# Input layer norm and low-rank projection start-up in the front stage: first token tile moved to the scalar engine, transposes, weight split and vector-engine order rearranged

A Trainium2 kernel in raw Bass, reviewed for correctness before it was run.

## The reference

~~~python
import math
import jax, jax.numpy as jnp
from jax import lax
import numpy as np
D_MODEL = 2048
BATCH = 1
SEQ = 256
DEPTH = 1
N_META = 16
RWKV_HEAD = 64
RWKV_HEADS = D_MODEL // RWKV_HEAD
RWKV_DIM = RWKV_HEADS * RWKV_HEAD
DECAY_LORA = 96
ICL_LORA = 96
GATE_LORA = 256
DECAY_SCALE = math.exp(-0.5)
GN_EPS = 64e-5
POOL_WINDOWS = (2, 4, 8, 16)
POOL_GROUPS = len(POOL_WINDOWS)
POOL_DIM = D_MODEL // 2
POOL_GROUP_DIM = POOL_DIM // POOL_GROUPS
N_BRANCHES = 2
RWKV_SPLITS = (RWKV_DIM, RWKV_DIM, RWKV_DIM, DECAY_LORA, ICL_LORA, GATE_LORA)
RWKV_COLS = sum(RWKV_SPLITS)
IN_COLS = RWKV_COLS + POOL_DIM + N_BRANCHES * D_MODEL
PEER_HEADS = 8
PEER_TOPK = 16
N_KEYS = 128
N_EXPERTS = N_KEYS * N_KEYS
PEER_KEY_DIM = 256
PEER_HALF = PEER_KEY_DIM // 2
PEER_BLOCK = 128
DN_ALPHA = (2.0 * DEPTH) ** 0.25
DN_BETA = (8.0 * DEPTH) ** -0.25
LN_EPS = 1e-5
kernel_name = 'hybrid_rwkv7_pool_peer_deepnorm'
def layer_norm(x, g, b):
    xf = x.astype(jnp.float32)
    mu = jnp.mean(xf, axis=-1, keepdims=True)
    var = jnp.mean(jnp.square(xf - mu), axis=-1, keepdims=True)
    return ((xf - mu) * lax.rsqrt(var + LN_EPS) * g + b).astype(x.dtype)
def token_shift(u):
    return jnp.pad(u[:, :-1], ((0, 0), (1, 0), (0, 0)))
def rwkv7_scan(r, w, k, v, kk, a):
    def step(S, inp):
        r_t, w_t, k_t, v_t, kk_t, a_t = inp
        sa = jnp.einsum('bhij,bhj->bhi', S, -kk_t)
        S = (S * w_t[:, :, None, :]
             + sa[..., None] * (kk_t * a_t)[:, :, None, :]
             + v_t[..., None] * k_t[:, :, None, :])
        y_t = jnp.einsum('bhij,bhj->bhi', S, r_t)
        return S, y_t
    B, T, H, N = r.shape
    xs = tuple(jnp.moveaxis(z, 1, 0) for z in (r, w, k, v, kk, a))
    S0 = jnp.zeros((B, H, N, N), jnp.float32)
    _, y = lax.scan(step, S0, xs)
    return jnp.moveaxis(y, 0, 1)
def rwkv7_branch(p, mu_shift, w0, w_w2, a0, w_a2, w_g2, k_k, k_a, r_k, gn_g, gn_b):
    B, T, _ = p.shape
    pf = p.astype(jnp.float32)
    pf = pf + (token_shift(pf) - pf) * mu_shift
    cuts = np.cumsum(RWKV_SPLITS)[:-1].tolist()
    r, k, v, wl, al, gl = jnp.split(pf, cuts, axis=-1)
    decay = jnp.exp(-DECAY_SCALE * jax.nn.sigmoid(w0 + jnp.tanh(wl) @ w_w2))
    a = jax.nn.sigmoid(a0 + al @ w_a2)
    g = jax.nn.sigmoid(gl) @ w_g2
    heads = lambda z: z.reshape(B, T, RWKV_HEADS, RWKV_HEAD)
    kk = heads(k * k_k)
    kk = kk / jnp.maximum(jnp.linalg.norm(kk, axis=-1, keepdims=True), 1e-12)
    k = k * (1.0 + (a - 1.0) * k_a)
    r_h, k_h, v_h, a_h, w_h = heads(r), heads(k), heads(v), heads(a), heads(decay)
    y = rwkv7_scan(r_h, w_h, k_h, v_h, kk, a_h)
    ym = jnp.mean(y, axis=-1, keepdims=True)
    yv = jnp.mean(jnp.square(y - ym), axis=-1, keepdims=True)
    y = ((y - ym) * lax.rsqrt(yv + GN_EPS)).reshape(B, T, RWKV_DIM) * gn_g + gn_b
    bonus = jnp.sum(r_h * k_h * r_k, axis=-1, keepdims=True) * v_h
    y = (y + bonus.reshape(B, T, RWKV_DIM)) * g
    return y.astype(p.dtype)
def causal_pool_minus_identity(u, window):
    T = u.shape[1]
    c = jnp.pad(jnp.cumsum(u, axis=1), ((0, 0), (1, 0), (0, 0)))
    t = jnp.arange(T)
    lo = jnp.maximum(t + 1 - window, 0)
    cnt = jnp.minimum(t + 1, window).astype(jnp.float32)
    return (c[:, 1:] - c[:, lo]) / cnt[None, :, None] - u
def pool_branch(u, w_pool, pool_scale):
    B, T, _ = u.shape
    ug = u.astype(jnp.float32).reshape(B, T, POOL_GROUPS, POOL_GROUP_DIM)
    pooled = jnp.stack([causal_pool_minus_identity(ug[:, :, gi], win)
                        for gi, win in enumerate(POOL_WINDOWS)], axis=2)
    mixed = jnp.einsum('btgc,gcd->btgd', pooled, w_pool).reshape(B, T, POOL_DIM)
    return (mixed * pool_scale).astype(u.dtype)
def peer_ffn(h, w_q, sub_keys, u_table, v_table):
    B, T, D = h.shape
    xt = h.reshape(B * T, D)
    n = xt.shape[0]
    q = (xt @ w_q).reshape(n, PEER_HEADS, 2, PEER_HALF)
    s = jnp.einsum('nhpc,pkc->nhpk', q, sub_keys).astype(jnp.float32)
    sv, si = lax.top_k(s, PEER_TOPK)
    cand = (sv[:, :, 0, :, None] + sv[:, :, 1, None, :]).reshape(n, PEER_HEADS, PEER_TOPK * PEER_TOPK)
    cand_idx = (si[:, :, 0, :, None] * N_KEYS + si[:, :, 1, None, :]).reshape(n, PEER_HEADS, PEER_TOPK * PEER_TOPK)
    top_s, pos = lax.top_k(cand, PEER_TOPK)
    experts = jnp.take_along_axis(cand_idx, pos, axis=-1)
    gates = jax.nn.softmax(top_s, axis=-1)
    n_pad = (-n) % PEER_BLOCK
    xb = jnp.pad(xt, ((0, n_pad), (0, 0))).reshape(-1, PEER_BLOCK, D)
    eb = jnp.pad(experts, ((0, n_pad), (0, 0), (0, 0))).reshape(-1, PEER_BLOCK, PEER_HEADS, PEER_TOPK)
    gb = jnp.pad(gates, ((0, n_pad), (0, 0), (0, 0))).reshape(-1, PEER_BLOCK, PEER_HEADS, PEER_TOPK)
    def block(args):
        xblk, eblk, gblk = args
        u = u_table[eblk]
        act = jax.nn.gelu(jnp.einsum('nd,nhkd->nhk', xblk, u).astype(jnp.float32), approximate=False) * gblk
        v = v_table[eblk]
        return jnp.einsum('nhk,nhkd->nd', act.astype(v.dtype), v)
    out = lax.map(block, (xb, eb, gb)).reshape(-1, D)[:n]
    return out.reshape(B, T, D).astype(h.dtype)
def setup_inputs(seed: int = 0) -> dict:
    key = jax.random.key(seed)
    ks = iter(jax.random.split(key, 40))
    nrm = lambda shape, scale: jax.random.normal(next(ks), shape, jnp.float32) * scale
    uni = lambda shape, lo, hi: jax.random.uniform(next(ks), shape, jnp.float32, lo, hi)
    L, D = DEPTH, D_MODEL
    return {
        'x': nrm((BATCH, SEQ, D), 1.0),
        'meta_tokens': nrm((N_META, D), 1.0),
        'ln_in_g': 1.0 + nrm((D,), 0.05),
        'ln_in_b': nrm((D,), 0.05),
        'w_in': nrm((L, D, IN_COLS), D ** -0.5),
        'mu_shift': uni((L, RWKV_COLS), 0.0, 1.0),
        'w0': uni((L, RWKV_DIM), -4.0, 2.0),
        'w_w2': nrm((L, DECAY_LORA, RWKV_DIM), DECAY_LORA ** -0.5),
        'a0': nrm((L, RWKV_DIM), 0.5),
        'w_a2': nrm((L, ICL_LORA, RWKV_DIM), ICL_LORA ** -0.5),
        'w_g2': nrm((L, GATE_LORA, RWKV_DIM), GATE_LORA ** -0.5),
        'k_k': 0.85 + nrm((L, RWKV_DIM), 0.05),
        'k_a': 1.0 + nrm((L, RWKV_DIM), 0.05),
        'r_k': nrm((L, RWKV_HEADS, RWKV_HEAD), 0.1),
        'gn_g': 1.0 + nrm((L, RWKV_DIM), 0.05),
        'gn_b': nrm((L, RWKV_DIM), 0.05),
        'w_pool': nrm((L, POOL_GROUPS, POOL_GROUP_DIM, POOL_GROUP_DIM), POOL_GROUP_DIM ** -0.5),
        'pool_scale': 1.0 + nrm((L, POOL_DIM), 0.1),
        'b_gate': nrm((L, N_BRANCHES, D), 0.1),
        'w_branch_a': nrm((L, RWKV_DIM, D), RWKV_DIM ** -0.5),
        'w_branch_b': nrm((L, POOL_DIM, D), POOL_DIM ** -0.5),
        'w_out': nrm((L, D, D), DN_BETA * D ** -0.5),
        'ln1_g': 1.0 + nrm((L, D), 0.05),
        'ln1_b': nrm((L, D), 0.05),
        'w_q_peer': nrm((L, D, PEER_HEADS * PEER_KEY_DIM), D ** -0.5),
        'sub_keys': nrm((L, 2, N_KEYS, PEER_HALF), PEER_HALF ** -0.5),
        'u_table': nrm((L, N_EXPERTS, D), D ** -0.5),
        'v_table': nrm((L, N_EXPERTS, D), DN_BETA),
        'ln2_g': 1.0 + nrm((L, D), 0.05),
        'ln2_b': nrm((L, D), 0.05),
    }
def reference(x, meta_tokens, ln_in_g, ln_in_b, w_in, mu_shift, w0, w_w2, a0, w_a2, w_g2,
              k_k, k_a, r_k, gn_g, gn_b, w_pool, pool_scale, b_gate, w_branch_a, w_branch_b,
              w_out, ln1_g, ln1_b, w_q_peer, sub_keys, u_table, v_table, ln2_g, ln2_b):
    B = x.shape[0]
    meta = jnp.broadcast_to(meta_tokens[None].astype(x.dtype), (B, N_META, D_MODEL))
    h = layer_norm(jnp.concatenate([meta, x], axis=1), ln_in_g, ln_in_b)
    T = h.shape[1]
    for l in range(DEPTH):
        p = h @ w_in[l]
        p_rwkv = p[..., :RWKV_COLS]
        p_pool = p[..., RWKV_COLS:RWKV_COLS + POOL_DIM]
        p_gate = p[..., RWKV_COLS + POOL_DIM:].reshape(B, T, N_BRANCHES, D_MODEL)
        ya = rwkv7_branch(p_rwkv, mu_shift[l], w0[l], w_w2[l], a0[l], w_a2[l], w_g2[l],
                          k_k[l], k_a[l], r_k[l], gn_g[l], gn_b[l])
        yb = pool_branch(p_pool, w_pool[l], pool_scale[l])
        gate = jax.nn.sigmoid(p_gate + b_gate[l])
        merged = gate[:, :, 0] * (ya @ w_branch_a[l]) + gate[:, :, 1] * (yb @ w_branch_b[l])
        h = layer_norm(DN_ALPHA * h + merged @ w_out[l], ln1_g[l], ln1_b[l])
        h = layer_norm(DN_ALPHA * h + peer_ffn(h, w_q_peer[l], sub_keys[l], u_table[l], v_table[l]),
                       ln2_g[l], ln2_b[l])
    return h[:, N_META:]
_drawn_inputs = setup_inputs
def setup_inputs(seed=0):
    import zlib
    import numpy as np
    out = dict(_drawn_inputs(seed))
    spreads = {}
    factors = {}
    for name, (base, spread) in spreads.items():
        noise = np.random.default_rng([zlib.crc32(name.encode()), seed]).standard_normal(out[name].shape)
        drawn = base * np.exp(spread * noise) if base else spread * noise
        out[name] = __import__('jax').numpy.asarray(drawn.astype(out[name].dtype))
    for name, factor in factors.items():
        out[name] = (out[name] * factor).astype(out[name].dtype)
    return out
~~~

## The kernel before

This version passed the check below.

Parts that the change does not touch are left out, as marked.

~~~python
import concourse.bass as bass
from concourse import mybir
from contextlib import ExitStack
import numpy as np
F32 = mybir.dt.float32
I32 = mybir.dt.int32
U32 = mybir.dt.uint32
F32R = mybir.dt.float32r
ALU = mybir.AluOpType
ACT = mybir.ActivationFunctionType
AX = mybir.AxisListType
P = 128
D = 2048
KT = D // P
META = 16
SEQ = 256
T = META + SEQ
TT = SEQ // P
HEAD = 64
PAIRS = D // P
CH = 64
NCH = 5
TP = NCH * CH
PAD = TP - T
DECAY_LORA = ICL_LORA = 96
GATE_LORA = 256
DECAY = float(np.exp(-0.5))
GN_EPS = 64e-5
LN_EPS = 1e-5
LORA0 = 3 * D
POOL0 = LORA0 + DECAY_LORA + ICL_LORA + GATE_LORA
POOL_DIM = D // 2
POOL_WINDOWS = (2, 4, 8, 16)
GATE0 = POOL0 + POOL_DIM
HEADS = 8
TOPK = 16
N_KEYS = 128
ALPHA = 2.0 ** 0.25
LEVELS = 6
RU = 6
C_ID, C_IOTA, NKEPT = 0, 128, 144
C_ONES, C_SCAN, C_SU, C_IU, C_M1, C_IST, C_LEV = 0, 128, 448, 512, 576, 640, 704
C_CEN = C_LEV + 64 * LEVELS
C_BLK = C_CEN + 64
NCONST = C_BLK + 2
HALF = CH // 2
ROW_ALIGN = 512
# ... lines 48 to 71 left out
NRAW, NVEC = 12, 19
class Core:
    def __init__(self, nc, ctx):
        self.nc, self.ctx, self.sems = nc, ctx, []
    def sem(self, name, kept=False):
        s = self.nc.alloc_semaphore(name)
# ... lines 78 to 83 left out
    def sb(self, name, shape, dt=F32, ctx=None, side="left", align=32):
        return (ctx or self.ctx).enter_context(self.nc.sbuf_tensor(name, shape, dt, side=side, align_bytes=align))
    def next_at(self):
        return -(-self.nc.sbuf_base // 32) * 32
    def over(self, name, shape, at):
        return self.nc.alloc_sbuf_tensor_at(name, shape, F32, offset=at)
    def ps(self, name, shape, ctx):
        return ctx.enter_context(self.nc.psum_tensor(name, shape, F32))
    def open_weights(self, w, ctx):
# ... lines 93 to 96 left out
        W, A, B = (x.rearrange("(k p) c -> p k c", p=P) for x in (w["w_in"][0], w["w_branch_a"][0], w["w_branch_b"][0]))
# ... lines 98 to 151 left out
    def round_half(self, act, g):
        wait(act, self.s_used, g - 2)
        act.wait_ge(self.s_raw[g % 3], 16 * (g // 3) + 16)
        self.nc.scalar.copy(self.w_high[g % 3][:].bitcast(F32R), self.w_raw[g % 3][:]).then_inc(self.s_rounded, 1)
    def rest_half(self, dve, g):
        dve.wait_ge(self.s_rounded, g + 1)
        rest_bits(self.nc.vector, self.w_rest[g % 3][:], self.w_raw[g % 3][:], self.w_high[g % 3][:]).then_inc(self.s_split, 1)
def wait(eng, sem, value):
    if not isinstance(value, int) or value > 0:
        eng.wait_ge(sem, value)
def leading_bits(nc, high, x):
    return nc.vector.tensor_copy(high.bitcast(F32R), x)
def rest_bits(eng, low, x, high):
    return eng.tensor_tensor(low.bitcast(F32R), x, high, ALU.subtract)
def split(nc, high, low, x):
    leading_bits(nc, high, x)
    nc.vector.drain()
    return rest_bits(nc.vector, low, x, high)
def product(nc, out, wts, x, start, stop):
    (wh, wl), (xh, xl) = wts, x
    for n, (a, b) in enumerate(((wh, xh), (wh, xl), (wl, xh))):
        mm = nc.tensor.matmul(out, a.bitcast(F32R), b.bitcast(F32R), start=start and n == 0, stop=stop and n == 2)
    return mm
def front_stage(k, w):
    nc = k.nc
    with ExitStack() as ctx:
        sb = lambda name, shape: k.sb(name, shape, ctx=ctx)
        lraw, lhigh, lrest = (sb(f"lora_weights{n}", [P, KT, POOL0 - LORA0]) for n in ("", "_high", "_rest"))
        turned = [sb(f"x_turned{i}", [P, KT, P]) for i in range(TT)]
        meta_turned = sb("meta_turned", [P, KT, META])
        raw, gb_raw, gb = sb("raw_vectors", [P, 2, P]), sb("ln_in_rows", [2 * KT, P]), sb("ln_in_vectors", [P, 2 * KT])
        stats, mv, rs = sb("ln_stats", [P, 3, 4, 6]), sb("ln_mean_var", [P, 3, 2]), sb("ln_rstd", [P, 3, 2])
        xm = turned[1][0:META].rearrange("p k t -> p (k t)")
        gam, bet = (t[:].rearrange("p k t -> p (k t)") for t in turned)
        tp = [*k.project, k.ps("turn", [P, 512], ctx)]
        pv = k.ps("turn_vectors", [P, 512], ctx)
        pp = [k.ps(f"lora_project{i}", [P, T], ctx) for i in range(4)]
        s_meta, s_x = k.sem("in_meta"), [k.sem("in_x0"), k.sem("in_x1")]
        s_id, s_gb_raw, s_gb_turn, s_gb = k.sem("in_identity"), k.sem("in_ln_rows"), k.sem("in_ln_turned"), k.sem("in_ln_vectors")
        s_const, s_zero, s_raw, s_pv, s_om = (k.sem(f"in_{n}") for n in ("const", "zero", "raw", "vectors_turned", "one_minus_mu"))
        s_var, s_rstd, s_h = k.sem("in_var"), k.sem("in_rstd"), k.sem("in_h")
        s_turn, s_meta_ev, s_ev, s_hT = k.sem("in_turned"), k.sem("in_meta_evacuated"), k.sem("in_evacuated"), k.sem("in_hT")
        s_w, s_wround, s_wsplit = [k.sem(f"lora_w{g}") for g in range(4)], k.sem("lora_rounded"), k.sem("lora_split")
        s_mm, s_own, s_mix, s_wide = k.sem("lora_projected"), k.sem("lora_own"), k.sem("lora_mixed"), k.sem("in_gamma_beta")
        ident = k.kept[:, C_ID:C_ID + P]
        tiles = [(xm, META), (k.h[:, 0, :], P), (k.h[:, 1, :], P)]
        ORDER4 = (2, 3, 0, 1)
        PIECES = ((0, 0), (0, 1), (1, 0), (1, 1), (0, 2), (1, 2), (0, 3), (1, 3))
        QK, HK = KT // 4, KT // 2
        block = ctx.enter_context(nc.Block())
        @block.sync
        def _(sp):
            for t in range(TT):
                sp.dma_start(k.h[:, t, :], w["x"][0, t * P:(t + 1) * P, :]).then_inc(s_x[t], 16)
            src = w["w_in"][0].rearrange("(k p) c -> p k c", p=P)
            for g in range(4):
                sp.dma_start(lraw[:, QK * g:QK * g + QK, :], src[:, QK * g:QK * g + QK, LORA0:POOL0]).then_inc(s_w[g], 16)
            for g in range(3):
                k.load_half(sp, g)
            sp.dma_start(k.const[:], w["consts"][:, NKEPT:NKEPT + NCONST]).then_inc(s_const, 16)
            for n, (dst, g) in enumerate(((gam, "ln_in_g"), (bet, "ln_in_b"))):
                sp.wait_ge(s_hT, 2 + PIECES.index((n, 3)))
                sp.dma_start(dst, row_broadcast(w[g])).then_inc(s_wide, 16)
            for g in range(3, 6):
                k.load_half(sp, g)
            sp.wait_ge(s_const, 16)
        @block.gpsimd
        def _(pool):
            mu = w["mu_shift"][0, 0:3 * D].rearrange("(r c) -> r c", c=P)
            nc.gpsimd.memset(raw[:], 0.0).then_inc(s_zero, 1)
            nc.gpsimd.memset(k.mu_lora[:], 0.0).then_inc(s_zero, 1)
            pool.wait_ge(s_zero, 2)
            rows = [mu] + [w[n][0].rearrange("(r c) -> r c", c=P) for n in ("w0", "a0", "k_k", "k_a")]
            rows += [w["r_k"][0].rearrange("(r two) c -> r (two c)", two=2)]
            rows += [w[n][0].rearrange("(r c) -> r c", c=P) for n in ("gn_g", "gn_b")]
            rows += [w["b_gate"][0].rearrange("b (r c) -> (b r) c", c=P), w["pool_scale"][0].rearrange("(r c) -> r c", c=P)]
            at = 0
            for r in rows:
                done = 0
                while done < r.shape[0]:
                    n = min(r.shape[0] - done, P - at % P)
                    pool.dma_start(raw[at % P:at % P + n, at // P, :], r[done:done + n, :]).then_inc(s_raw, 16)
                    done, at = done + n, at + n
            for i, (c0, n) in enumerate(k.lora_tiles):
                pool.dma_start(k.mu_lora[0:n, i:i + 1], w["mu_shift"][0, c0:c0 + n].rearrange("(n a) -> n a", a=1)).then_inc(s_raw, 16)
        n_dma = 10 + len(k.lora_tiles)
        @block.tensor
        def _(pe):
            pe.wait_ge(s_id, 16)
            pe.wait_ge(s_gb_raw, 32)
            nc.tensor.transpose(pv[:, 256:256 + 2 * KT], gb_raw[:], ident[0:2 * KT, 0:2 * KT]).then_inc(s_gb_turn, 1)
            pe.wait_ge(s_h, 1)
            for kt in range(KT):
                mm = nc.tensor.transpose(tp[0][:, kt * META:(kt + 1) * META], xm[:, kt * P:(kt + 1) * P], ident[0:META, 0:META])
            mm.then_inc(s_turn, 1)
            def turn(n):
                t, q = PIECES[n]
                pe.wait_ge(s_h, t + 2)
                if n == 2:
                    pe.wait_ge(s_meta_ev, 1)
                if n > 2:
                    pe.wait_ge(s_ev, n - 2)
                for j in range(4):
                    mm = nc.tensor.transpose(tp[(n + 1) % 3][:, j * P:(j + 1) * P], k.h[:, t, (4 * q + j) * P:(4 * q + j + 1) * P], ident)
                mm.then_inc(s_turn, 1)
            for n in range(4):
                turn(n)
            pe.wait_ge(s_raw, 16 * n_dma)
            pe.wait_ge(s_gb, 1)
            nc.tensor.transpose(pv[:, 0:P], raw[:, 0, :], ident)
            nc.tensor.transpose(pv[:, P:2 * P], raw[:, 1, :], ident).then_inc(s_pv, 1)
            def project(i, g):
                c0, n = k.lora_tiles[i]
                for kt in range(QK * g, QK * g + QK):
                    mm = product(nc, pp[i][0:n, :], [x[:, kt, c0 - LORA0:c0 - LORA0 + n] for x in (lhigh, lrest)],
                                 (k.hT_high[:, kt, :], k.hT[:, kt, :]), kt == 0, kt == KT - 1)
                return mm
            def quarter_ready(g):
                pe.wait_ge(s_hT, 1 + TT * (g + 1))
                pe.wait_ge(s_wsplit, g + 1)
            for g in range(2):
                quarter_ready(g)
                for n, i in enumerate(ORDER4):
                    project(i, g)
                    if g == 0 and n % 2:
                        turn(3 + n)
                        turn(4 + n)
            for i in ORDER4:
                for g in range(2, 4):
                    if i == ORDER4[0]:
                        quarter_ready(g)
                    mm = project(i, g)
                mm.then_inc(s_mm, 1)
            for kt in range(KT):
                g, kh = divmod(kt, HK)
                if kh == 0:
                    pe.wait_ge(k.s_split, g + 1)
                mm = product(nc, k.project[0][:, 0:T], (k.w_high[g][:, kh, :], k.w_rest[g][:, kh, :]),
                             (k.hT_high[:, kt, :], k.hT[:, kt, :]), kt == 0, kt == KT - 1)
                if kh == HK - 1:
                    mm.then_inc(k.s_used, 1)
        @block.scalar
        def _(act):
            act.dma_start(xm, w["meta_tokens"]).then_inc(s_meta, 16)
            act.dma_start(k.kept[:], w["consts"][:, 0:NKEPT]).then_inc(s_id, 16)
            for n, g in enumerate(("ln_in_g", "ln_in_b")):
                act.dma_start(gb_raw[n * KT:(n + 1) * KT, :], w[g].rearrange("(r c) -> r c", c=P)).then_inc(s_gb_raw, 16)
            def root(i):
                n = tiles[i][1]
                act.wait_ge(s_var, i + 1)
                nc.scalar.activation(rs[0:n, i, 1:2], rs[0:n, i, 0:1], ACT.Sqrt).then_inc(s_rstd, 1)
            root(0)
            act.wait_ge(s_gb_turn, 1)
            nc.scalar.copy(gb[:], pv[:, 256:256 + 2 * KT]).then_inc(s_gb, 1)
            def round_lora(g):
                act.wait_ge(s_w[g], 16)
                nc.scalar.copy(lhigh[:, QK * g:QK * g + QK, :].bitcast(F32R), lraw[:, QK * g:QK * g + QK, :]).then_inc(s_wround, 1)
            root(1)
            act.wait_ge(s_gb, 1)
            round_lora(0)
            for n, (t, q) in enumerate(PIECES):
                if n == 1:
                    root(2)
                if (t, q) in ((0, 2), (0, 3)):
                    round_lora(q - 1)
                act.wait_ge(s_turn, n + 2)
                for j in range(4):
                    kt = 4 * q + j
                    ins = nc.scalar.activation(turned[t][:, kt, :], tp[(n + 1) % 3][:, j * P:(j + 1) * P], ACT.Identity,
                                               scale=gb[:, kt:kt + 1], bias=gb[:, KT + kt:KT + kt + 1])
                ins.then_inc(s_ev, 1)
            round_lora(3)
            for g in range(3):
                k.round_half(act, g)
            def own(n):
                i = ORDER4[n]
                c = k.lora_tiles[i][1]
                act.wait_ge(s_mm, n + 1)
                nc.scalar.activation(k.lora[0:c, i, :], pp[i][0:c, :], ACT.Copy, scale=k.om_lora[0:c, i:i + 1]).then_inc(s_own, 1)
            def curve(n, f):
                i = ORDER4[n]
                c = k.lora_tiles[i][1]
                act.wait_ge(s_mix, n + 1)
                nc.scalar.activation(k.lora[0:c, i, :], k.lora[0:c, i, :], f)
            act.wait_ge(s_om, 1)
            own(0)
            own(1)
            curve(0, ACT.Sigmoid)
            curve(1, ACT.Sigmoid)
            own(2)
            curve(2, ACT.Tanh)
            own(3)
        @block.vector
        def _(dve):
            v, d = nc.vector, nc.vector.drain
            def measure(i):
                x, n = tiles[i]
                for j in range(4):
                    v.bn_stats(stats[0:n, i, j, :], x[:, 512 * j:512 * (j + 1)])
                d()
                v.bn_aggr(mv[0:n, i, :], stats[0:n, i, :, :])
                d()
                v.tensor_scalar(rs[0:n, i, 0:1], mv[0:n, i, 1:2], LN_EPS, None, ALU.add)
                d()
                v.reciprocal(rs[0:n, i, 0:1], rs[0:n, i, 0:1]).then_inc(s_var, 1)
            def centre(i):
                x, n = tiles[i]
                dve.wait_ge(s_rstd, i + 1)
                v.tensor_scalar(x, x, mv[0:n, i, 0:1], rs[0:n, i, 1:2], ALU.subtract, ALU.mult).then_inc(s_h, 1)
            def rounded(n):
                t, q = PIECES[n]
                own, at = slice(4 * q, 4 * q + 4), slice(META + t * P, META + (t + 1) * P)
                dve.wait_ge(s_ev, n + 1)
                v.tensor_copy(k.hT_high[:, own, at].bitcast(F32R), turned[t][:, own, :])
                d()
                rest_bits(v, k.hT[:, own, at], turned[t][:, own, :], k.hT_high[:, own, at]).then_inc(s_hT, 1)
            dve.wait_ge(s_meta, 16)
            measure(0)
            dve.wait_ge(s_x[0], 16)
            measure(1)
            centre(0)
            centre(1)
            dve.wait_ge(s_x[1], 16)
            measure(2)
            dve.wait_ge(s_gb, 1)
            dve.wait_ge(s_turn, 1)
            wide = lambda c: gb[:, c * KT:(c + 1) * KT].rearrange("p (k a) -> p k a", a=1).to_broadcast((P, KT, META))
            v.tensor_tensor(meta_turned[:], tp[0][:, 0:KT * META].rearrange("p (k t) -> p k t", t=META), wide(0), ALU.mult).then_inc(s_meta_ev, 1)
            d()
            v.tensor_tensor(meta_turned[:], meta_turned[:], wide(1), ALU.add)
            centre(2)
            d()
            v.tensor_copy(k.hT_high[:, :, 0:META].bitcast(F32R), meta_turned[:])
            d()
            rest_bits(v, k.hT[:, :, 0:META], meta_turned[:], k.hT_high[:, :, 0:META]).then_inc(s_hT, 1)
            def rest_lora(g):
                dve.wait_ge(s_wround, g + 1)
                rest_bits(v, lrest[:, QK * g:QK * g + QK, :], lraw[:, QK * g:QK * g + QK, :], lhigh[:, QK * g:QK * g + QK, :]).then_inc(s_wsplit, 1)
            rounded(0)
            rest_lora(0)
            rounded(2)
            rounded(1)
            rounded(3)
            rest_lora(1)
            rounded(4)
            rounded(5)
            rest_lora(2)
            rounded(6)
            rounded(7)
            rest_lora(3)
            dve.wait_ge(s_pv, 1)
            v.tensor_copy(k.vec[:, 0:8, :], pv[:, 0:P].rearrange("p (v r) -> p v r", r=16))
            v.tensor_copy(k.vec[:, 8:NRAW, :], pv[:, P:P + 64].rearrange("p (v r) -> p v r", r=16))
            v.tensor_copy(k.pool_scale[:], pv[:, P + 64:P + 72])
            v.tensor_scalar(k.om_lora[:], k.mu_lora[:], -1.0, 1.0, ALU.mult, ALU.add).then_inc(s_om, 1)
            d()
            v.tensor_scalar(k.vec[:, V_OMR:V_OMV + 1, :], k.vec[:, V_MUR:V_MUV + 1, :], -1.0, 1.0, ALU.mult, ALU.add)
            v.tensor_scalar(k.vec[:, V_W0H:V_A0H + 1, :], k.vec[:, V_W0:V_A0 + 1, :], 0.5, None, ALU.mult)
            v.tensor_scalar(k.vec[:, V_KAH, :], k.vec[:, V_KA, :], 0.5, None, ALU.mult)
            v.tensor_scalar(k.vec[:, V_KAC, :], k.vec[:, V_KA, :], -0.5, 1.0, ALU.mult, ALU.add)
            for g in range(3):
                k.rest_half(dve, g)
            def mix(n):
                i = ORDER4[n]
                c = k.lora_tiles[i][1]
                dve.wait_ge(s_own, n + 1)
                v.scalar_tensor_tensor(out=k.lora[0:c, i, 1:T], in0=pp[i][0:c, 0:T - 1], scalar=k.mu_lora[0:c, i:i + 1],
                                       in1=k.lora[0:c, i, 1:T], op0=ALU.mult, op1=ALU.add).then_inc(s_mix, 1)
            def residual(g, op, t):
                v.tensor_tensor(k.h[:, t, :], k.h[:, t, :], g, op)
            dve.wait_ge(s_wide, 32)
            dve.wait_ge(s_turn, 1 + 4 * TT)
            residual(gam, ALU.mult, 0)
            mix(0)
# ... lines 426 to 432 left out
PE_ORDER = (
# ... lines 434 to 439 left out
ACT_ORDER = (
# ... lines 441 to 446 left out
DVE_ORDER = (
# ... lines 448 to 453 left out
WINDOWS_AT = ((1, 0), (1, 2))
GATES = 4
CARRIED = (1, 2, 3)
STREAM = ("split", "f", "e")
# ... lines 458 to 473 left out
def rwkv_stage(k, w):
    nc = k.nc
    with ExitStack() as ctx:
# ... lines 477 to 479 left out
        HK = KT // 2
# ... lines 481 to 549 left out
        def _(pe):
# ... lines 551 to 663 left out
            def s_(c, p, par):
                wait(pe, q["Uc"], p * 5 + c + 1)
                if c < NCH - 1:
                    if c == 0:
                        wait(pe, q["off"], min(p + 2, PAIRS))
                    by_head(s_ps, by_token(par, 1, c), by_token(par, 2, c), stop=False)
                    by_head(s_ps, by_token(par, 0, c), u, start=False).then_inc(q["Snew"], 1)
                else:
                    output(c, p, par)
            def gv(_, p, par):
                wait(pe, q["sqr"], p + 1)
                nc.tensor.matmul(var_ps, ones, ysq[:], start=True, stop=True).then_inc(q["var"], 1)
            schedule(PE_ORDER, {"f": f, "lw": lw, "la": la, "lg": lg, "nm": nm, "bo": bo, "gr": gr, "rb": rb, "t": t,
                                "Z": Z, "T": T_, "r": r_, "u": u_, "s": s_, "gv": gv})
            f(3 * KT, PAIRS + 5, 0)
        @block.scalar
        def _(act):
# ... lines 681 to 683 left out
            def e(i, p, par):
# ... lines 685 to 692 left out
                wait(act, k.s_used, p * 6 + 2 * i + 2)
                nc.scalar.activation(t[:, real], pr[(3 * p + i) % 2][:, 0:T], ACT.Copy, scale=cur[par][:, o:o + 1]).then_inc(q["own"], 1)
            def kn_(_, p, par):
                wait(act, q["shifted"], p * 3 + 3)
                wait(act, q["st"], p)
                nc.scalar.activation(kn[:, real], kx[par][:, real], ACT.Copy, scale=cur[par][:, V_KK:V_KK + 1])
            def sq_(_, p, par):
                wait(act, q["shifted"], p * 3 + 3)
                wait(act, q["norm"], p)
                nc.scalar.activation(sq[:, real], kx[par][:, real], ACT.Square, scale=cur[par][:, V_KK:V_KK + 1]).then_inc(q["ksq"], 1)
            def lw(_, p, par):
                wait(act, q["csum"], p)
                wait(act, q["lora_mm"], p * 3 + 1)
                nc.scalar.activation(sg[:, real], low[:, 0:T], ACT.Tanh, scale=0.5, bias=cur[par][:, V_W0H:V_W0H + 1]).then_inc(q["sig"], 1)
            def la(_, p, par):
                wait(act, q["st"], p)
                wait(act, q["lora_mm"], p * 3 + 2)
                nc.scalar.activation(am[:, real], low[:, 0:T], ACT.Tanh, scale=0.5, bias=cur[par][:, V_A0H:V_A0H + 1]).then_inc(q["sig"], 1)
            def lg(_, p, par):
                wait(act, q["done"], p - 2)
                wait(act, q["lora_mm"], p * 3 + 3)
                nc.scalar.copy(gate[p % 3][:], low[:, 0:SEQ]).then_inc(q["sig"], 1)
            def ex(_, p, par):
                wait(act, q["endc"], p)
# ... lines 717 to 719 left out
                nc.scalar.activation(pi[:, real], cs[:, real], ACT.Exp, scale=DECAY)
                nc.scalar.activation(pm[:, real], csm[:, real], ACT.Exp, scale=-DECAY).then_inc(q["exps"], 1)
            def nm(_, p, par):
                wait(act, q["st"], p)
                wait(act, q["norm"], p + 1)
                nc.scalar.activation(rn[:, real], low[:, 0:T], ACT.Sqrt).then_inc(q["nroot"], 1)
            def ab(_, p, par):
                wait(act, q["shifted"], p * 3 + 3)
                wait(act, q["tok"], p * 2)
                nc.scalar.copy(flat(vst), v[par][:, real]).then_inc(q["vst"], 1)
            def t(j, p, par):
                wait(act, q["tok_mm"], p * 2 + j + 1)
                n = min(8, 3 * NCH - 2 - 8 * j) * CH
                dst = tok[par][:].rearrange("p a b -> p (a b)")[:, 8 * j * CH:8 * j * CH + n]
                nc.scalar.copy(dst, low[:, 0:n]).then_inc(q["tok"], 1)
            def r_(c, p, par):
                wait(act, q["rhs"], p * 5 + c + 1)
                nc.scalar.copy(rhs[:], rhs_ps).then_inc(q["rhsc"], 1)
            def u_(c, p, par):
                wait(act, q["U"], p * 5 + c + 1)
                nc.scalar.copy(u[:], u_ps).then_inc(q["Uc"], 1)
            def y(_, p, par):
                wait(act, q["done"], p)
                wait(act, q["Yo"], p * 4 + 4)
                nc.scalar.activation(ysq[:], y_ps, ACT.Square).then_inc(q["sqr"], 1)
                nc.scalar.copy(yc[:], y_ps).then_inc(q["Yc"], 1)
            def lo(_, p, par):
                wait(act, q["Z"], p * 2)
                wait(act, q["maskT"], p + 1)
                nc.scalar.activation(lto[:], c3(inv[0][:, 0:TP]), ACT.Copy, scale=upper).then_inc(q["off"], 1)
            def yf(_, p, par):
                wait(act, q["Y"], p * LEVELS + LEVELS - 1)
                nc.scalar.activation(ys[par][:, :, 0:HALF], yb[:], ACT.Copy, scale=upper)
                nc.scalar.activation(ys[par][:, :, HALF:CH], yb[:], ACT.Copy, scale=lower).then_inc(q["Yfull"], 1)
            def gv(_, p, par):
                wait(act, q["done"], p)
                wait(act, q["var"], p + 1)
                nc.scalar.activation(rstd[:], var_ps, ACT.Sqrt, scale=1.0 / HEAD, bias=eps[:, 0:1]).then_inc(q["vsqrt"], 1)
                if p == PAIRS - 1:
                    k.round_half(act, k.merge_at + 2)
                    k.round_half(act, k.merge_at + 3)
            def ge(_, p, par):
                wait(act, q["y"], p + 1)
                nc.scalar.copy(k.ya_high[:, p, :].bitcast(F32R), yc[:]).then_inc(q["yhigh"], 1)
            wait(act, q["zero"], n_zero)
            schedule(ACT_ORDER, {"split": sp_, "e": e, "kn": kn_, "sq": sq_, "lw": lw, "la": la, "lg": lg, "ex": ex, "nm": nm, "ab": ab, "t": t,
# ... lines 766 to 769 left out
        def _(dve):
# ... lines 771 to 779 left out
            def e(i, p, par):
# ... lines 781 to 790 left out
                t = (r, kx, v)[i][par][:, PAD + 1:]
                wait(dve, q["own"], p * 3 + i + 1)
                n.scalar_tensor_tensor(out=t, in0=pr[tile % 2][:, 0:T - 1], scalar=cur[par][:, m:m + 1], in1=t,
                                       op0=ALU.mult, op1=ALU.add).then_inc(q["shifted"], 1)
# ... lines 795 to 844 left out
            def Z(i, p, par):
                if i == 0:
# ... lines 847 to 854 left out
                    return
                wait(dve, q["Z"], p * 2 + (1 if i == 1 else 2))
                n0 = chunks(i).start
                if i == 1:
# ... lines 859 to 891 left out
            def s_(c, p, par):
                if c < NCH - 1:
# ... lines 894 to 898 left out
                    else:
                        ins = n.tensor_scalar(new, s_ps, end, None, ALU.mult)
                    ins.then_inc(q["S"], 1)
                    if p == PAIRS - 1 and c in (2, 3):
                        window(c + 2)
# ... lines 904 to 919 left out
            def gy(_, p, par):
                if p == PAIRS - 1:
                    k.rest_half(dve, k.merge_at + 3)
                wait(dve, q["yhigh"], p + 1)
                rest_bits(n, k.ya_rest[:, p, :], yc[:], k.ya_high[:, p, :]).then_inc(q["done"], 1)
            wait(dve, q["zero"], n_zero)
            schedule(DVE_ORDER, {"split": rest, "cv": cv, "e": e, "la": la, "lk": lk, "nr": nr, "bo": bo, "ks": ks, "rs": rs, "kb": kb,
# ... lines 927 to 952 left out
def merge_stage(k, w):
    nc = k.nc
    groups = len(POOL_WINDOWS)
    with ExitStack() as ctx:
        HK = KT // 2
        parts = [(n, h) for n, kts in enumerate((KT, KT, KT, KT // 2)) for h in range(kts // HK)]
        PARTS = len(parts)
# ... lines 960 to 987 left out
        def _(pe):
            def tile(m, n, xs, between=None):
                hs = [j for j, (o, _) in enumerate(parts) if o == n]
                for j in hs:
# ... lines 992 to 1022 left out
            pe.wait_ge(k.s_out_split, 1)
            pe.wait_ge(s_sum, KT - 1)
            pe.wait_ge(s_done, 4)
            for kh in range(4):
# ... lines 1027 to 1031 left out
        def _(act):
            for m in range(KT):
                for j, (n, h) in enumerate(parts):
# ... lines 1035 to 1037 left out
                    if j == 0 and m:
                        act.wait_ge(s_sum, m)
                        nc.scalar.copy(k.mT_high[:, m - 1, :].bitcast(F32R), gt[(m - 1) % 2][:, 0, :]).then_inc(s_high, 1)
                    if n < 2 and h == 1:
                        wait(act, s_done, m - 1)
                        act.wait_ge(k.s_used, g + 1)
                        nc.scalar.activation(gt[m % 2][:, n, :], ps[m % 2][n][:, 0:SEQ], ACT.Sigmoid,
                                             bias=k.vec[:, V_BG0 + n, m:m + 1]).then_inc(s_gate, 1)
                    if m == KT - 1 and (n, h) == (2, 0):
                        act.wait_ge(k.s_used, gates_read)
                        for i in range(2):
                            act.wait_ge(k.s_out_w[i], 16)
                            nc.scalar.copy(out_parts[i][0].bitcast(F32R), k.out_raw[i][:]).then_inc(k.s_out_round, 1)
                    if m == 0 and j == 3:
                        for y in range(2 * groups):
                            act.wait_ge(s_mix, y // 2 * 2 + 2)
                            nc.scalar.activation(k.ybT_high[:, y, :].bitcast(F32R), mixed(y), ACT.Copy,
                                                 scale=k.pool_scale[:, y:y + 1]).then_inc(s_yb_high, 1)
            act.wait_ge(s_sum, KT)
            nc.scalar.copy(k.mT_high[:, KT - 1, :].bitcast(F32R), gt[(KT - 1) % 2][:, 0, :]).then_inc(s_high, 1)
        @block.vector
        def _(dve):
            v = nc.vector
            def keep(m):
                dve.wait_ge(s_high, m + 1)
                rest_bits(v, k.mT[:, m, :], gt[m % 2][:, 0, :], k.mT_high[:, m, :]).then_inc(s_done, 1)
            def rest_out(i):
                dve.wait_ge(k.s_out_round, i + 1)
                rest_bits(v, out_parts[i][1], k.out_raw[i][:], out_parts[i][0]).then_inc(k.s_out_split, 1)
            pool_window(nc, k.pool_in[:, 2 * groups - 1, :], sums, POOL_WINDOWS[-1]).then_inc(s_window, 1)
            for m in range(KT):
                for j, (n, h) in enumerate(parts):
# ... lines 1070 to 1087 left out
                    if n == 3:
                        dve.wait_ge(k.s_used, g + 1)
                        v.tensor_tensor(gt[m % 2][:, 1, :], gt[m % 2][:, 1, :], ps[m % 2][3][:, 0:SEQ], ALU.mult)
                        v.drain()
                        v.tensor_tensor(gt[m % 2][:, 0, :], gt[m % 2][:, 0, :], gt[m % 2][:, 1, :], ALU.add).then_inc(s_sum, 1)
            keep(KT - 1)
def residual(k, x, ps):
# ... lines 1095 to 1133 left out
def route(k, dve, h, t, halves=False):
# ... lines 1135 to 1143 left out
    if halves:
# ... lines 1145 to 1152 left out
        v.max_index(ti[:, rest], tv[:, rest], k.cand2[:])
        v.tensor_tensor(k.gates[:, t, h, :], tv[:], tv[:, 0:1].to_broadcast((P, TOPK)), ALU.subtract).then_inc(k.s_shift, 1)
        d()
        experts(k, h, t, rest).then_inc(k.s_idx, 1)
# ... lines 1157 to 1159 left out
    v.tensor_scalar(pij[:, 1], ti[:], 15, None, ALU.bitwise_and)
    v.tensor_tensor(k.gates[:, t, h, :], tv[:], tv[:, 0:1].to_broadcast((P, TOPK)), ALU.subtract).then_inc(k.s_shift, 1)
    d()
    v.tensor_copy(pf[:], pij[:])
# ... lines 1164 to 1175 left out
def out_stage(k, w):
    nc = k.nc
    NB, QK = D // 512, KT // 4
    QUARTERS = 4 * NB
    RING = {0: 0, 2: 1, 3: 2}
    with ExitStack() as ctx:
# ... lines 1182 to 1196 left out
        GB = slice(P, P + 2)
        ident = k.kept[:, C_ID:C_ID + P]
        def sync(sp):
            for g in range(2, QUARTERS):
# ... lines 1201 to 1209 left out
                if g in (7, 8):
                    dst, src = ((k.gam, "ln1_g"), (k.bet, "ln1_b"))[g - 7]
                    sp.dma_start(dst[:], row_broadcast(w[src][0])).then_inc(k.s_gb, 16)
                if g in (11, 13):
                    k.load_query(sp, w, 2, g // 2 - 5)
# ... lines 1215 to 1217 left out
        def tensor(pe):
# ... lines 1219 to 1280 left out
            query(last).then_inc(s_qmm, 1)
            pe.wait_ge(s_rstd, 1)
            nc.tensor.transpose(ps[2][1][0:2, 0:P], pair, ident).then_inc(s_pair_turn, 1)
            part(last, 0, 1, 1)
# ... lines 1285 to 1302 left out
        def scalar(act):
            def rounded(g):
                if g >= 4:
                    n, q4 = divmod(g - 4, 4)
                    (act.wait_ge(s_used, 3 * n + q4 + 1) if q4 < 3 else act.wait_ge(s_mm, TT * n + 2))
                act.wait_ge(s_w[g % 2], 16 * (g // 2) + 16)
                nc.scalar.copy(wh[g % 4].bitcast(F32R), raw[g % 2][:]).then_inc(s_round, 1)
            def root(t):
                act.wait_ge(s_var, t + 1)
                nc.scalar.activation(k.rs[:, t, 2:3], k.rs[:, t, 1:2], ACT.Sqrt).then_inc(s_rt, 1)
            def turned(c):
                act.wait_ge(s_tp, c + 1)
                for j in range(4):
                    kt = 4 * c + j
                    nc.scalar.activation(k.h1T[:, kt, 0:P], tp[(c + 1) % 2][:, j * P:(j + 1) * P], ACT.Copy,
                                         scale=k.h1T[:, kt, P:P + 1]).then_inc(s_tc, 1)
            for g in range(2, QUARTERS):
                rounded(g)
                if g == 4:
                    nc.scalar.activation(k.rs[:, 0, 3:4], ident[:, 0:1], ACT.Sqrt)
                if g == 8:
                    act.wait_ge(s_key_turn, 1)
                    nc.scalar.copy(k.kT[:], tp[0][:, 0:2 * P].rearrange("p (s c) -> p s c", s=2)).then_inc(s_key, 1)
                    nc.scalar.copy(k.h1T[:, :, GB], tp[0][:, 2 * P:2 * P + 2 * KT].rearrange("p (c k) -> p k c", c=2)).then_inc(s_key, 1)
                    act.wait_ge(s_key, 2)
                if g in (9, 13):
# ... lines 1329 to 1333 left out
            for i in range(2):
                nc.scalar.copy(k.qT[i][:, 0:P + 2], raw_query[i][:, 0:P + 2]).then_inc(s_q, 1)
            act.wait_ge(s_side_mm, 1)
            nc.scalar.copy(side, tp[0][0:2, 0:2 * P].rearrange("p (s c) -> p s c", s=2)).then_inc(s_side, 1)
            act.wait_ge(s_smm, 1)
            for i in range(2):
                ins = nc.scalar.activation(k.sc[:, 0, i, :], score[i], ACT.Copy, scale=k.rs[:, 0, 2:3])
            ins.then_inc(k.s_s, 1)
            exps(k, act, 0, 0)
        def vector(dve):
            def rest(g):
                dve.wait_ge(s_round, g + 1)
                rest_bits(nc.vector, wt[g % 4], raw[g % 2][:], wh[g % 4]).then_inc(s_split, 1)
            def evacuate(n, t):
                dve.wait_ge(s_mm, TT * n + t + 1)
                x = k.h[:, t, quarter(n)]
                residual(k, x, ps[n][t][:]).then_inc(s_ev, 1)
            def first_tile():
# ... lines 1352 to 1354 left out
                nc.vector.bn_stats(k.stats[:, 0, NB - 1, :], x(NB - 1))
                norm_variance(nc, k.stats[:, 0], k.mv[:, 0], k.rs[:, 0]).then_inc(s_var, 1)
                nc.vector.tensor_scalar(pair[:, 0:1], k.mv[:, 0, 0:1], -1.0, None, ALU.mult)
                dve.wait_ge(s_rt, 1)
                norm_refine(nc, k.rs[:, 0])
                nc.vector.tensor_tensor(pair[:, 1:2], k.rs[:, 0, 0:1], k.rs[:, 0, 2:3], ALU.mult).then_inc(s_rstd, 1)
                dve.wait_ge(k.s_gb, 32)
                dve.wait_ge(s_tp, 4)
# ... lines 1363 to 1382 left out
def route_peer_stage(k, w, out):
    nc = k.nc
    RV, RD, UNIT = 5, 8, 4
    AHEAD = 3
    TAIL = UNIT
    SLOTS = TT * HEADS * TOPK
    UNITS = SLOTS // UNIT
    PER_HEAD = TOPK // UNIT
    PER_TILE = UNITS // TT
    CLOSER = PER_TILE + 8
    with ExitStack() as ctx:
# ... lines 1394 to 1414 left out
        WIDE_MM, WIDE_COPY = (PER_TILE - 8, PER_TILE - 4), (PER_TILE - 4, PER_TILE)
# ... lines 1416 to 1426 left out
        WRITE = ((0, 1, 2, 3), (2, 3, 0, 1))
        OUT_MM = TT * (D // 512)
# ... lines 1429 to 1817 left out
_INS = ["x", "meta_tokens", "ln_in_g", "ln_in_b", "w_in", "mu_shift", "w0", "w_w2", "a0", "w_a2", "w_g2", "k_k", "k_a", "r_k",
        "gn_g", "gn_b", "w_pool", "pool_scale", "b_gate", "w_branch_a", "w_branch_b", "w_out", "ln1_g", "ln1_b", "w_q_peer",
        "sub_keys", "u_table", "v_table", "ln2_g", "ln2_b"]
def kernel(**inputs):
# ... lines 1822 to 1828 left out
    w = {n[3:]: nc.dram_tensor(n, a.shape, _mybir.dt.from_np(a.dtype), kind="ExternalInput").ap() for n, a in arrays.items()}
    out = nc.dram_tensor("out", (1, SEQ, D), F32, kind="ExternalOutput").ap()
# ... lines 1831 to 1834 left out
~~~

## The change

The change shortens the path to the first projection matmul. The scalar engine normalises token tile 0 itself, using two accumulating activations, a reciprocal on the vector engine and four 512-column in-place passes, while the vector engine handles the meta rows and tile 1. The transpose pieces are reordered so that both tiles' first quarter arrives first. The first quarter of the low-rank weights is split so that the gate tile used first is rounded before the rest, and vector work is interleaved to feed the tensor engine sooner.

~~~diff
--- before.py
+++ after.py
@@ -181,8 +181,12 @@
         meta_turned = sb("meta_turned", [P, KT, META])
         raw, gb_raw, gb = sb("raw_vectors", [P, 2, P]), sb("ln_in_rows", [2 * KT, P]), sb("ln_in_vectors", [P, 2 * KT])
         stats, mv, rs = sb("ln_stats", [P, 3, 4, 6]), sb("ln_mean_var", [P, 3, 2]), sb("ln_rstd", [P, 3, 2])
         xm = turned[1][0:META].rearrange("p k t -> p (k t)")
+        scrap, sums = turned[0][:].rearrange("p k t -> p (k t)"), sb("first_sums", [P, 4])
+        total, minus_mean, squares, shift = (sums[:, i:i + 1] for i in range(4))
+        s_sum, s_squares, s_first_var, s_first_root = (k.sem(f"in_first_{n}") for n in ("sum", "squares", "var", "root"))
+        s_first = k.sem("in_first_h")
         gam, bet = (t[:].rearrange("p k t -> p (k t)") for t in turned)
         tp = [*k.project, k.ps("turn", [P, 512], ctx)]
         pv = k.ps("turn_vectors", [P, 512], ctx)
         pp = [k.ps(f"lora_project{i}", [P, T], ctx) for i in range(4)]
@@ -195,9 +199,10 @@
         s_mm, s_own, s_mix, s_wide = k.sem("lora_projected"), k.sem("lora_own"), k.sem("lora_mixed"), k.sem("in_gamma_beta")
         ident = k.kept[:, C_ID:C_ID + P]
         tiles = [(xm, META), (k.h[:, 0, :], P), (k.h[:, 1, :], P)]
         ORDER4 = (2, 3, 0, 1)
-        PIECES = ((0, 0), (0, 1), (1, 0), (1, 1), (0, 2), (1, 2), (0, 3), (1, 3))
+        PIECES = ((0, 0), (1, 0), (0, 1), (1, 1), (0, 2), (1, 2), (0, 3), (1, 3))
+        FIRST, OTHERS = slice(*(c - LORA0 for c in (k.lora_tiles[2][0], k.lora_tiles[2][0] + P))), [slice(0, k.lora_tiles[2][0] - LORA0), slice(k.lora_tiles[3][0] - LORA0, POOL0 - LORA0)]
         QK, HK = KT // 4, KT // 2
         block = ctx.enter_context(nc.Block())
         @block.sync
         def _(sp):
@@ -245,9 +250,12 @@
                 mm = nc.tensor.transpose(tp[0][:, kt * META:(kt + 1) * META], xm[:, kt * P:(kt + 1) * P], ident[0:META, 0:META])
             mm.then_inc(s_turn, 1)
             def turn(n):
                 t, q = PIECES[n]
-                pe.wait_ge(s_h, t + 2)
+                if t:
+                    pe.wait_ge(s_h, 2 + min(q, 1))
+                else:
+                    pe.wait_ge(s_first, q + 1)
                 if n == 2:
                     pe.wait_ge(s_meta_ev, 1)
                 if n > 2:
                     pe.wait_ge(s_ev, n - 2)
@@ -267,12 +275,14 @@
                                  (k.hT_high[:, kt, :], k.hT[:, kt, :]), kt == 0, kt == KT - 1)
                 return mm
             def quarter_ready(g):
                 pe.wait_ge(s_hT, 1 + TT * (g + 1))
-                pe.wait_ge(s_wsplit, g + 1)
+                pe.wait_ge(s_wsplit, g + 2 if g else 1)
             for g in range(2):
                 quarter_ready(g)
                 for n, i in enumerate(ORDER4):
+                    if g == 0 and n == 1:
+                        pe.wait_ge(s_wsplit, 2)
                     project(i, g)
                     if g == 0 and n % 2:
                         turn(3 + n)
                         turn(4 + n)
@@ -295,33 +305,52 @@
             act.dma_start(xm, w["meta_tokens"]).then_inc(s_meta, 16)
             act.dma_start(k.kept[:], w["consts"][:, 0:NKEPT]).then_inc(s_id, 16)
             for n, g in enumerate(("ln_in_g", "ln_in_b")):
                 act.dma_start(gb_raw[n * KT:(n + 1) * KT, :], w[g].rearrange("(r c) -> r c", c=P)).then_inc(s_gb_raw, 16)
-            def root(i):
+            def root(j):
+                i = (0, 2)[j]
                 n = tiles[i][1]
-                act.wait_ge(s_var, i + 1)
+                act.wait_ge(s_var, j + 1)
                 nc.scalar.activation(rs[0:n, i, 1:2], rs[0:n, i, 0:1], ACT.Sqrt).then_inc(s_rstd, 1)
+            def round_lora(g, own=slice(0, POOL0 - LORA0)):
+                act.wait_ge(s_w[g], 16)
+                return nc.scalar.copy(lhigh[:, QK * g:QK * g + QK, own].bitcast(F32R), lraw[:, QK * g:QK * g + QK, own])
+            act.wait_ge(s_x[0], 16)
+            nc.scalar.activation(scrap, k.h[:, 0, :], ACT.Copy, accum_out=total).then_inc(s_sum, 1)
+            act.wait_ge(s_sum, 1)
+            nc.scalar.activation(minus_mean, total, ACT.Copy, scale=-1.0 / D).then_inc(s_sum, 1)
             root(0)
-            act.wait_ge(s_gb_turn, 1)
-            nc.scalar.copy(gb[:], pv[:, 256:256 + 2 * KT]).then_inc(s_gb, 1)
-            def round_lora(g):
-                act.wait_ge(s_w[g], 16)
-                nc.scalar.copy(lhigh[:, QK * g:QK * g + QK, :].bitcast(F32R), lraw[:, QK * g:QK * g + QK, :]).then_inc(s_wround, 1)
+            act.wait_ge(s_sum, 2)
+            nc.scalar.activation(scrap, k.h[:, 0, :], ACT.Square, bias=minus_mean, accum_out=squares).then_inc(s_squares, 1)
+            act.wait_ge(s_first_var, 1)
+            nc.scalar.activation(rs[:, 1, 1:2], rs[:, 1, 0:1], ACT.Sqrt).then_inc(s_first_root, 1)
+            act.wait_ge(s_first_root, 1)
+            nc.scalar.activation(shift, minus_mean, ACT.Copy, scale=rs[:, 1, 1:2]).then_inc(s_first_root, 1)
+            act.wait_ge(s_first_root, 2)
+            for q in range(4):
+                x = k.h[:, 0, 512 * q:512 * q + 512]
+                nc.scalar.activation(x, x, ACT.Identity, scale=rs[:, 1, 1:2], bias=shift).then_inc(s_first, 1)
+                if q == 1:
+                    act.wait_ge(s_gb_turn, 1)
+                    nc.scalar.copy(gb[:], pv[:, 256:256 + 2 * KT]).then_inc(s_gb, 1)
             root(1)
             act.wait_ge(s_gb, 1)
-            round_lora(0)
             for n, (t, q) in enumerate(PIECES):
                 if n == 1:
-                    root(2)
-                if (t, q) in ((0, 2), (0, 3)):
-                    round_lora(q - 1)
+                    round_lora(0, FIRST).then_inc(s_wround, 1)
+                if n == 2:
+                    for own in OTHERS:
+                        ins = round_lora(0, own)
+                    ins.then_inc(s_wround, 1)
+                if n in (4, 6):
+                    round_lora(n // 2 - 1).then_inc(s_wround, 1)
                 act.wait_ge(s_turn, n + 2)
                 for j in range(4):
                     kt = 4 * q + j
                     ins = nc.scalar.activation(turned[t][:, kt, :], tp[(n + 1) % 3][:, j * P:(j + 1) * P], ACT.Identity,
                                                scale=gb[:, kt:kt + 1], bias=gb[:, KT + kt:KT + kt + 1])
                 ins.then_inc(s_ev, 1)
-            round_lora(3)
+            round_lora(3).then_inc(s_wround, 1)
             for g in range(3):
                 k.round_half(act, g)
             def own(n):
                 i = ORDER4[n]
@@ -343,63 +372,68 @@
             own(3)
         @block.vector
         def _(dve):
             v, d = nc.vector, nc.vector.drain
-            def measure(i):
+            def measure(i, between=None):
                 x, n = tiles[i]
                 for j in range(4):
                     v.bn_stats(stats[0:n, i, j, :], x[:, 512 * j:512 * (j + 1)])
+                    if j == 0 and between:
+                        between()
                 d()
                 v.bn_aggr(mv[0:n, i, :], stats[0:n, i, :, :])
                 d()
                 v.tensor_scalar(rs[0:n, i, 0:1], mv[0:n, i, 1:2], LN_EPS, None, ALU.add)
                 d()
                 v.reciprocal(rs[0:n, i, 0:1], rs[0:n, i, 0:1]).then_inc(s_var, 1)
-            def centre(i):
+            def first_var():
+                dve.wait_ge(s_squares, 1)
+                v.tensor_scalar(squares, squares, 1.0 / D, LN_EPS, ALU.mult, ALU.add)
+                d()
+                v.reciprocal(rs[:, 1, 0:1], squares).then_inc(s_first_var, 1)
+            def centre(i, own):
                 x, n = tiles[i]
-                dve.wait_ge(s_rstd, i + 1)
+                x = x[:, own]
+                dve.wait_ge(s_rstd, i // 2 + 1)
                 v.tensor_scalar(x, x, mv[0:n, i, 0:1], rs[0:n, i, 1:2], ALU.subtract, ALU.mult).then_inc(s_h, 1)
             def rounded(n):
                 t, q = PIECES[n]
                 own, at = slice(4 * q, 4 * q + 4), slice(META + t * P, META + (t + 1) * P)
                 dve.wait_ge(s_ev, n + 1)
                 v.tensor_copy(k.hT_high[:, own, at].bitcast(F32R), turned[t][:, own, :])
                 d()
                 rest_bits(v, k.hT[:, own, at], turned[t][:, own, :], k.hT_high[:, own, at]).then_inc(s_hT, 1)
+            def rest_lora(g, own=slice(0, POOL0 - LORA0)):
+                at = slice(QK * g, QK * g + QK)
+                return rest_bits(v, lrest[:, at, own], lraw[:, at, own], lhigh[:, at, own])
+            wide = lambda c: gb[:, c * KT:(c + 1) * KT].rearrange("p (k a) -> p k a", a=1).to_broadcast((P, KT, META))
             dve.wait_ge(s_meta, 16)
             measure(0)
-            dve.wait_ge(s_x[0], 16)
-            measure(1)
-            centre(0)
-            centre(1)
+            centre(0, slice(0, D))
             dve.wait_ge(s_x[1], 16)
-            measure(2)
+            measure(2, first_var)
             dve.wait_ge(s_gb, 1)
             dve.wait_ge(s_turn, 1)
-            wide = lambda c: gb[:, c * KT:(c + 1) * KT].rearrange("p (k a) -> p k a", a=1).to_broadcast((P, KT, META))
             v.tensor_tensor(meta_turned[:], tp[0][:, 0:KT * META].rearrange("p (k t) -> p k t", t=META), wide(0), ALU.mult).then_inc(s_meta_ev, 1)
-            d()
+            centre(2, slice(0, 512))
+            centre(2, slice(512, D))
             v.tensor_tensor(meta_turned[:], meta_turned[:], wide(1), ALU.add)
-            centre(2)
-            d()
+            rounded(0)
             v.tensor_copy(k.hT_high[:, :, 0:META].bitcast(F32R), meta_turned[:])
             d()
             rest_bits(v, k.hT[:, :, 0:META], meta_turned[:], k.hT_high[:, :, 0:META]).then_inc(s_hT, 1)
-            def rest_lora(g):
-                dve.wait_ge(s_wround, g + 1)
-                rest_bits(v, lrest[:, QK * g:QK * g + QK, :], lraw[:, QK * g:QK * g + QK, :], lhigh[:, QK * g:QK * g + QK, :]).then_inc(s_wsplit, 1)
-            rounded(0)
-            rest_lora(0)
-            rounded(2)
+            dve.wait_ge(s_wround, 1)
+            rest_lora(0, FIRST).then_inc(s_wsplit, 1)
             rounded(1)
-            rounded(3)
-            rest_lora(1)
-            rounded(4)
-            rounded(5)
-            rest_lora(2)
-            rounded(6)
-            rounded(7)
-            rest_lora(3)
+            dve.wait_ge(s_wround, 2)
+            for own in OTHERS:
+                ins = rest_lora(0, own)
+            ins.then_inc(s_wsplit, 1)
+            for g in range(1, 4):
+                rounded(2 * g)
+                rounded(2 * g + 1)
+                dve.wait_ge(s_wround, g + 2)
+                rest_lora(g).then_inc(s_wsplit, 1)
             dve.wait_ge(s_pv, 1)
             v.tensor_copy(k.vec[:, 0:8, :], pv[:, 0:P].rearrange("p (v r) -> p v r", r=16))
             v.tensor_copy(k.vec[:, 8:NRAW, :], pv[:, P:P + 64].rearrange("p (v r) -> p v r", r=16))
             v.tensor_copy(k.pool_scale[:], pv[:, P + 64:P + 72])
~~~

## The check

The check is the build for the chip, then a run in the instruction-level simulator with its race detector on. The run must end, and the outputs must be finite and agree with the reference within bounds. The ways it can end:

A. it passes
B. a data race: two accesses to the same memory (SBUF, PSUM or DRAM) that nothing orders, a PSUM bank conflict among them
C. a semaphore race: a wait that different increments can meet, or an increment or clear that is not ordered with a wait and can change what the wait sees
D. deadlock or hang: instructions wait on each other for ever, whether the build finds the cycle, the simulator stops, or the run times out
E. NaN or inf turns up in an output or on the way
F. wrong values: finite, but they differ from the reference by more than the check allows
G. a read of memory that was never written or still holds another tile's data, or an access out of bounds
H. the build refuses the kernel: no space, an operand or instruction that the hardware rules do not allow, or a check of the builder such as low-precision accumulation
I. the chip stops the program with an error

## The review, before the run

**Same-engine ordering on the vector engine (highest risk).** The old sequence on `meta_turned` was multiply, `d()`, add, `centre(2)`, `d()`, copy. The new sequence is:

- `v.tensor_tensor(meta_turned[:], tp[0]..., wide(0), ALU.mult).then_inc(s_meta_ev, 1)`
- `centre(2, slice(0, 512))`
- `centre(2, slice(512, D))`
- `v.tensor_tensor(meta_turned[:], meta_turned[:], wide(1), ALU.add)`

The add reads and rewrites all 256 columns that the multiply wrote. `centre` contains no drain, only `dve.wait_ge(s_rstd, i // 2 + 1)`. The second `s_rstd` increment comes from `root(1)`, which waits for `s_var` 2, raised before the multiply. `s_meta_ev` is awaited only by the tensor engine in `turn(2)`, and its effect returns to the vector engine at the earliest through `s_ev` 3, in `rounded(2)`. So no semaphore chain carries the multiply's completion to the add.

Two unrelated vector instructions lie between them. The Trainium skill's VectorE page says program order does not make a same-engine read-after-write safe. It also reports that one intervening vector instruction removed the stale read on silicon, so values would probably be right. A detector that accepts only drains and semaphores would still report it.

The surrounding code never relies on distance. `k.vec[:, 0:8, :]` is followed by three other instructions and still gets `d()`. In `route`, `ti` is written, `gates` is computed, then `d()`. The scalar engine waits on its own `s_gb` despite later activations in between. The add-to-copy pair is covered by the drain inside `rounded(0)`; multiply-to-add is not.

**Scalar chain for tile 0.** Safe:
- `total` to `minus_mean` is covered by `s_sum` 1, and `minus_mean` to Square by `s_sum` 2.
- `squares` to the vector engine goes by `s_squares`. The in-place update, `d()`, reciprocal and `s_first_var` follow.
- The root and `shift` are covered by `s_first_root` 1 and 2.
- `scrap` is `turned[0]`, while `xm` lies in `turned[1]`. The scalar engine's own later writes to `turned[0]` come after `s_first_var`.

**k.h.** Tile 0 is read by the tensor engine after `s_first` q+1. Tile 1 needs `s_h` 2 for quarter 0 and 3 for the rest, matching three `centre` calls. The residual update waits for `s_turn` 9, after every transpose.

**PSUM.** Piece n uses `tp[(n+1)%3]`. Pieces 0 and 1 take banks 1 and 2. Piece 2 waits for `s_meta_ev`, and later pieces for `s_ev` n-2, so each bank is evacuated before reuse. `pv` keeps `s_gb_turn` and `s_gb`.

**Counts.**
- `s_hT` runs: piece 0, meta, piece 1 = 3, then 5, 7, 9, as `quarter_ready` requires. The gamma and beta loads wait for 8 and 9, after pieces 6 and 7.
- `s_wround` reaches 5. `s_wsplit` is 1 (gate tile), 2 (rest of quarter 0), then 3, 4, 5. The waits 1, 2, 3, 4, 5 match.
- `s_var` and `s_rstd` reach 2, with matching waits.

**Deadlock.** `s_gb` needs `s_first_var`, which the vector engine supplies inside `measure(2, first_var)` before waiting for `s_gb`. `turn(4)` needs `s_wsplit` 2, whose rounding is issued before scalar piece 2. No cycle found.

**Indices.** Assuming tile widths 96, 96, 128, 128, `FIRST` is 192:320 and `OTHERS` are 0:192 and 320:448, covering all 448 columns. The loop variable `own` is rebound by `def own(n)` before it is called.

**Numerics and space.** Two-pass variance and x·rstd − mean·rstd are sound in fp32. `sums` adds only 16 bytes of data per partition, and there are five new semaphores. `accum_out` is assumed to overwrite its destination.

The place that deserves the least trust is the undrained multiply-to-add on `meta_turned`.

A 0.31, B 0.60, C 0.02, D 0.02, E 0.01, F 0.01, G 0.01, H 0.02, I 0.00

Forecast: B.

## The result

The version failed with a data race.

~~~text
RaceCondition: Single-core race (core 0)
READ(meta_turned) without proper synchronization with prior op WRITE(meta_turned) which is DVE instruction #18, but this READ is only synchronized with DVE instructions through #17.
Prior Instruction I-548 : DVE TensorTensor wait:S[in_turned]>=1 out=[dt.float32@meta_turned_set:[[256, 128], [1, 256]]] in=[dt.float32@project0_set:[[512, 128], [1, 256]], dt.float32@ln_in_vectors_set:[[32, 128], [1, 16], [0, 16]]] op=AluOpType.mult  update:S[in_meta_evacuated]++1
Current Instruction I-553 : DVE TensorTensor out=[dt.float32@meta_turned_set:[[256, 128], [1, 256]]] in=[dt.float32@meta_turned_set:[[256, 128], [1, 256]], dt.float32@ln_in_vectors_set+16:[[32, 128], [1, 16], [0, 16]]] op=AluOpType.add 
~~~

## The repair

A later version passed the same check. Against the failing version:

~~~diff
--- before.py
+++ after.py
@@ -410,18 +410,19 @@
             measure(0)
             centre(0, slice(0, D))
             dve.wait_ge(s_x[1], 16)
             measure(2, first_var)
             dve.wait_ge(s_gb, 1)
             dve.wait_ge(s_turn, 1)
             v.tensor_tensor(meta_turned[:], tp[0][:, 0:KT * META].rearrange("p (k t) -> p k t", t=META), wide(0), ALU.mult).then_inc(s_meta_ev, 1)
             centre(2, slice(0, 512))
             centre(2, slice(512, D))
+            d()
             v.tensor_tensor(meta_turned[:], meta_turned[:], wide(1), ALU.add)
             rounded(0)
             v.tensor_copy(k.hT_high[:, :, 0:META].bitcast(F32R), meta_turned[:])
             d()
             rest_bits(v, k.hT[:, :, 0:META], meta_turned[:], k.hT_high[:, :, 0:META]).then_inc(s_hT, 1)
             dve.wait_ge(s_wround, 1)
             rest_lora(0, FIRST).then_inc(s_wsplit, 1)
             rounded(1)
             dve.wait_ge(s_wround, 2)
~~~

## Why

The fault is a missing drain between two vector instructions on `meta_turned`. The first is `v.tensor_tensor(meta_turned[:], tp[0]..., wide(0), ALU.mult).then_inc(s_meta_ev, 1)`. The second is `v.tensor_tensor(meta_turned[:], meta_turned[:], wide(1), ALU.add)`, which reads the product. The message names this pair: I-548 with `op=AluOpType.mult` and `update:S[in_meta_evacuated]++1`, and I-553 with `op=AluOpType.add`. Both cover the same 128 rows of 256 columns.

Before the change a `d()` stood directly after the multiply. The change put the two halves of `centre(2, ...)` in that place and dropped the drain. `centre` holds a wait and a `tensor_scalar`, but no drain.

The "#18" and "#17" of the message can be counted from the code, taking only computing instructions:

- `measure(0)` issues four `bn_stats`, one `bn_aggr`, one `tensor_scalar` and one `reciprocal`: numbers 1 to 7.
- `centre(0, slice(0, D))` is 8.
- `measure(2, first_var)` issues one `bn_stats` (9), then the two instructions of `first_var` (10, 11), then three `bn_stats` (12 to 14), `bn_aggr` (15), `tensor_scalar` (16) and `reciprocal` (17).
- The multiply is 18.

Number 17 is the `reciprocal` that raises `s_var` to 2. `root(1)` on the scalar engine waits for that value and raises `s_rstd` to 2, and both `centre(2, ...)` calls wait for it with `dve.wait_ge(s_rstd, i // 2 + 1)`. The vector engine therefore has proof of everything through 17, and nothing tells it that 18 has finished.

The multiply does raise `s_meta_ev`, but in the code shown only the tensor engine waits for that, in `turn(2)`. The two intervening instructions work on `k.h`, and distance in the queue does not count as an ordering for the detector.

The repair adds one line, `d()`, after `centre(2, slice(512, D))` and before the add. The drain holds the add until earlier vector work, the multiply included, is complete. The same ordering existed in the earlier version in another place, so this cures the fault and does not merely silence the check. Placing the drain after the two `centre` instructions lets them be issued before it.

The diff holds no other change, so this single line separates the failing version from the passing one. It also shows that the rest of the rearrangement raises no objection in this check: the scalar engine's chain for tile 0, the new order of `PIECES`, the split `rest_lora`, and the add-to-copy pair whose only drain is the one inside `rounded(0)`.

The evidence does not settle whether the failing version would have produced wrong values, because the detector stopped it first. A `d()` directly after the multiply, or a vector-engine wait on `s_meta_ev` before the add, should order the pair as well; neither was run in the new order.

## On a chip

Probably no harm in practice, but the order is not guaranteed. The Trainium skill's VectorE page reports stale data for an unsynchronised same-engine read directly after a write, and says that one intervening vector instruction removed it; here two lie between. That is a measurement on other instruction pairs, and nothing shown ran this kernel on a chip.

## The review in hindsight

The review was right in letter and place. The deciding step was following each semaphore to see whether it carried the multiply's completion back to the vector engine. It found that the second `s_rstd` increment descends from `s_var` 2, "raised before the multiply", and that `s_meta_ev` returns at the earliest through `s_ev` 3 in `rounded(2)`. The tool's "through #17" is that first finding, since instruction 17 is the `reciprocal` that raises `s_var`.

It also kept apart two questions that are easily merged: whether values would be stale on silicon, and whether a detector accepts queue distance as an ordering. The surrounding code's habit of draining even after several unrelated instructions supported the second answer. The repaired run bears out its statement that the add-to-copy pair is covered by the drain inside `rounded(0)`. No real flaw shows in the steps that mattered.

## What to carry to other kernels

When a change moves independent instructions into the place of a drain, list every write before that place that is read after it, and every access before it whose memory is written after it, and find for each the drain or the wait that carries its completion. A semaphore raised by an instruction orders nothing for its own engine unless that engine later waits on it or on something that follows from it. A wait that descends from an earlier instruction proves nothing about instructions issued after that one. Unrelated instructions in between may hide the hazard on silicon, but the race detector does not count them.
